# A change to a kernel

A Trainium2 kernel in raw Bass. Each change is traced through the code before it is run; then its result is given, and at the end why.

## The inputs

From the reference program:

~~~python
D_MODEL = 1024
BATCH = 1
SEQ = 512
DEPTH = 2
DEC_BATCH = 1
DEC_SEQ = 64
PAST_LEN = 512
CHUNK = 64
NORM_EPS = 1e-6
GLA_HEADS = 4
GLA_DV = D_MODEL // 2 // GLA_HEADS
GLA_DK = GLA_DV // 2
GLA_K = GLA_HEADS * GLA_DK
GLA_V = GLA_HEADS * GLA_DV
GLA_LR = 16
GLA_GATE_NORMALIZER = 16.0
RWKV_N = 64
RWKV_C = D_MODEL // 2
RWKV_HEADS = RWKV_C // RWKV_N
RWKV_W_LR = 64
RWKV_A_LR = 64
RWKV_G_LR = 128
RWKV_GN_EPS = 64e-5
GLA_COLS = 2 * GLA_K + 2 * GLA_V + GLA_LR
RWKV_COLS = 3 * RWKV_C + RWKV_W_LR + RWKV_A_LR + RWKV_G_LR
IN_COLS = GLA_COLS + RWKV_COLS
MIX_WIDTH = GLA_V + RWKV_C
D_FF = 2816
CONV_W = 3
kernel_name = 'hymba_gla_rwkv7_convffn_stream_step'
_drawn_inputs = setup_inputs
def setup_inputs(seed: int = 0) -> dict:
    key = jax.random.key(seed)
    ks = jax.random.split(key, 30)
    f32 = jnp.float32
    def nrm(k, shape, s):
        return jax.random.normal(k, shape, f32) * s
    return {
        'x_prompt': nrm(ks[0], (BATCH, SEQ, D_MODEL), 1.0),
        'x_sample': nrm(ks[1], (DEC_BATCH, DEC_SEQ, D_MODEL), 1.0),
        'state_gla': nrm(ks[2], (DEPTH, DEC_BATCH, GLA_HEADS, GLA_DK, GLA_DV), 0.1),
        'state_rwkv': nrm(ks[3], (DEPTH, DEC_BATCH, RWKV_HEADS, RWKV_N, RWKV_N), 0.1),
        'state_rwkv_shift': nrm(ks[4], (DEPTH, DEC_BATCH, RWKV_COLS), 1.0),
        'cache_ffn_conv': nrm(ks[5], (DEPTH, DEC_BATCH, CONV_W - 1, D_FF), 1.0),
        'norm_mix': 1.0 + nrm(ks[6], (DEPTH, D_MODEL), 0.02),
        'w_in': nrm(ks[7], (DEPTH, D_MODEL, IN_COLS), D_MODEL ** -0.5),
        'gla_gate_w2': nrm(ks[8], (DEPTH, GLA_LR, GLA_K), GLA_LR ** -0.5),
        'gla_gate_b': nrm(ks[9], (DEPTH, GLA_K), 0.1),
        'gla_norm_w': 1.0 + nrm(ks[10], (DEPTH, GLA_DV), 0.02),
        'rwkv_mu': jax.random.uniform(ks[11], (DEPTH, RWKV_COLS), f32),
        'rwkv_w0': nrm(ks[12], (DEPTH, RWKV_C), 0.5),
        'rwkv_w2': nrm(ks[13], (DEPTH, RWKV_W_LR, RWKV_C), 0.1),
        'rwkv_a0': nrm(ks[14], (DEPTH, RWKV_C), 0.1),
        'rwkv_a2': nrm(ks[15], (DEPTH, RWKV_A_LR, RWKV_C), 0.1),
        'rwkv_g2': nrm(ks[16], (DEPTH, RWKV_G_LR, RWKV_C), RWKV_G_LR ** -0.5),
        'rwkv_k_k': 0.85 + nrm(ks[17], (DEPTH, RWKV_C), 0.05),
        'rwkv_k_a': 1.0 + nrm(ks[18], (DEPTH, RWKV_C), 0.05),
        'rwkv_r_k': nrm(ks[19], (DEPTH, RWKV_HEADS, RWKV_N), 0.1),
        'rwkv_ln_w': 1.0 + nrm(ks[20], (DEPTH, RWKV_C), 0.02),
        'rwkv_ln_b': nrm(ks[21], (DEPTH, RWKV_C), 0.01),
        'w_out': nrm(ks[22], (DEPTH, MIX_WIDTH, D_MODEL), MIX_WIDTH ** -0.5),
        'norm_ffn': 1.0 + nrm(ks[23], (DEPTH, D_MODEL), 0.02),
        'ffn_w_up': nrm(ks[24], (DEPTH, D_MODEL, 2 * D_FF), D_MODEL ** -0.5),
        'ffn_conv_w': nrm(ks[25], (DEPTH, CONV_W, D_FF), CONV_W ** -0.5),
        'ffn_conv_b': nrm(ks[26], (DEPTH, D_FF), 0.01),
        'ffn_w_down': nrm(ks[27], (DEPTH, D_FF, D_MODEL), D_FF ** -0.5),
        'norm_final': 1.0 + nrm(ks[28], (D_MODEL,), 0.02),
    }
def setup_inputs(seed=0):
    import zlib
    import numpy as np
    out = dict(_drawn_inputs(seed))
    spreads = {}
    factors = {'gla_norm_w': 4.079,
     'rwkv_k_k': 14.052,
     'rwkv_ln_w': 5.299,
     'rwkv_ln_b': 21.455,
     'ffn_conv_b': 6.909,
     'norm_final': 7.498}
    for name, (base, spread) in spreads.items():
        noise = np.random.default_rng([zlib.crc32(name.encode()), seed]).standard_normal(out[name].shape)
        drawn = base * np.exp(spread * noise) if base else spread * noise
        out[name] = __import__('jax').numpy.asarray(drawn.astype(out[name].dtype))
    for name, factor in factors.items():
        out[name] = (out[name] * factor).astype(out[name].dtype)
    return out
~~~

## The kernel

This version passes the check below. Parts that the changes do not touch are left out, as marked.

~~~python
from contextlib import ExitStack
import concourse.bass as bass
from concourse import mybir
F32 = mybir.dt.float32
F32R = mybir.dt.float32r
BF16 = mybir.dt.bfloat16
ALU = mybir.AluOpType
ACT = mybir.ActivationFunctionType
P = 128
D = 1024
SEQ = 512
DEC = 64
DEPTH = 2
TOK = SEQ + DEC
C = 64
HT = TOK // 2
NCH = TOK // C
KT = D // P
# ... lines 19 to 22 left out
NP = RC // P
GLA_COLS = 2 * GK + 2 * GV + 16
RWKV_COLS = 3 * RC + 256
RT = RWKV_COLS // P
# ... lines 27 to 31 left out
FT = F // P // HALVES
# ... lines 33 to 37 left out
ROWS_A, ROWS_B = {}, {}
# ... lines 39 to 44 left out
NA = _n
# ... lines 46 to 50 left out
PAIRS = dict(rwkv=0, gla=RT // 2, out=RT // 2 + GT // 2, ffn=RT // 2 + GT // 2 + KT // 2)
FFN_PAIRS = FT + KT // 2
# ... lines 53 to 66 left out
PRE_DV = ["zc", "zg", "lr", "kk0", "kk1", "cum0", "kk2", "cum1", "kk3", "cum2", "cum3", "nl0", "nm0", "nl1", "nm1", "mx0",
# ... lines 68 to 75 left out
PE_F = ["gram", "tok", "L1A", "L1B", "L2A", "L2B", "L3A", "L3B", "L4A", "L4B", "L5A", "L5B"]
# ... lines 77 to 101 left out
def program(nc, x_prompt, x_sample, state_gla, state_rwkv, state_rwkv_shift, cache_ffn_conv,
# ... lines 103 to 106 left out
    with ExitStack() as ctx:
        def sb(name, shape, dt=F32, scope=ctx):
            return scope.enter_context(nc.sbuf_tensor(name, shape, dt))
        def sem(name):
            return ctx.enter_context(nc.semaphore(name))
        x = sb("x", [P, KT, TOK])
        ident = sb("ident", [P, P])
# ... lines 114 to 125 left out
        rows_g = sb("rows_g", [(2 * DEPTH + 1) * KT, P])
        gains = sb("gains", [P, (2 * DEPTH + 1) * KT])
        nrs = sb("nrs", [P, TOK])
        tsum = sb("tsum", [P, 5])
        trs = sb("trs", [P, 5])
        one_mu = sb("one_mu", [P, RT])
        scal = sb("scal", [P, 3])
# ... lines 133 to 143 left out
        raw = [sb(f"raw{s}", [P, FT * P]) for s in range(2)]
        whi = [sb(f"whi{s}", [P, FT * P], F32R) for s in range(2)]
        wlo = [sb(f"wlo{s}", [P, FT * P], F32R) for s in range(2)]
# ... lines 147 to 154 left out
        staged = flat[:, 0:3 * NP * C].rearrange("p (a h t) -> p a h t", a=3, h=NP)
# ... lines 156 to 172 left out
        tok = [cut([P, 2, 3, 2, C]) for _ in range(2)]
# ... lines 174 to 202 left out
        with ExitStack() as s2:
            xin = sb("xin", [P, 5, D], scope=s2)
        yout = xin
        RW = sb("RW", [P, RT + 2 * NP, TOK])
        R, KK, KA = RW[:, 0:RT], RW[:, RT:RT + NP], RW[:, RT + NP:RT + 2 * NP]
        cum = sb("cum", [P, NP, NCH * CP])
        G = sb("G", [P, GT, TOK])
        cg = sb("cg", [P, 2, NCH * CP])
# ... lines 211 to 213 left out
        PS = [ctx.enter_context(nc.psum_tensor(f"ps{i}", [P, 1024], F32)) for i in range(4)]
        def bank(b):
            return PS[b // 2][:, 512 * (b % 2):512 * (b % 2) + 512]
        gr = [bank(0), bank(1)]
        tk = [bank(2), bank(3)]
        zb, gb, pb = bank(4), bank(6), bank(7)
# ... lines 220 to 231 left out
        def pcol(name, j=0, n=1):
            at, _ = ROWS_A[name] if name in ROWS_A else (NA + ROWS_B[name][0], 0)
            return par[:, at + j:at + j + n]
        def gain(c, k):
            at = c // 2 + (c % 2) * DEPTH if c < 2 * DEPTH else 2 * DEPTH
            return gains[:, at * KT + k:at * KT + k + 1]
        x_loaded = [sem(f"x_loaded{b}") for b in range(5)]
        t_sum, t_rs, t_diag, t_wide = sem("t_sum"), sem("t_rs"), sem("t_diag"), sem("t_wide")
        rows_loaded = sem("rows_loaded")
        small_loaded = sem("small_loaded")
        wlr_loaded, wlr_scaled = sem("wlr_loaded"), sem("wlr_scaled")
        states_loaded = sem("states_loaded")
        w_loaded = [sem(f"w_loaded{s}") for s in range(2)]
        w_hi = [sem(f"w_hi{s}") for s in range(2)]
        w_lo = [sem(f"w_lo{s}") for s in range(2)]
        tile_done = [sem(f"tile_done{s}") for s in range(2)]
        psum_free = [sem(f"psum_free{s}") for s in range(2)]
# ... lines 249 to 254 stand in the diff
        n_acc = sem("n_acc")
        n_sum = sem("n_sum")
        n_rs = sem("n_rs")
        n_t = sem("n_t")
        gains_loaded, gains_turned, gains_ready = sem("gains_loaded"), sem("gains_turned"), sem("gains_ready")
        n_hi = sem("n_hi")
        n_lo = sem("n_lo")
        r_scaled, r_own, r_pad, r_out = sem("r_scaled"), sem("r_own"), sem("r_pad"), sem("r_out")
        silu_done = sem("silu_done")
        pre_pe = sem("pre_pe")
        pre_act = sem("pre_act")
        pre_dve = sem("pre_dve")
        st_pe = sem("st_pe")
        st_dve = sem("st_dve")
        pe_f, ac_f, dv_f, po_f = sem("pe_f"), sem("ac_f"), sem("dv_f"), sem("po_f")
# ... lines 270 to 274 left out
        po_s = sem("po_s")
# ... lines 276 to 287 left out
        def pre(order, l, name):
            return l * len(order) + order.index(name) + 1
        def nth(order, n, name):
            return n * len(order) + order.index(name) + 1
# ... lines 292 to 297 left out
        BLOCKS = [(0, DEC)] + [(DEC + P * b, P) for b in range(SEQ // P)]
        @block.sync
        def _(sp):
            def load(s, k, dst, src):
                sp.wait_ge(w_lo[s], k)
                sp.dma_start(dst, src).then_inc(w_loaded[s], 16)
            def in_tile(l, s, k, col):
                load(s, k, raw[s][:, 0:KT * P].rearrange("p (k m) -> p k m", m=P),
                     w_in[l].rearrange("(k p) c -> p k c", p=P)[:, :, bass.ds(col, P)])
            def x_block(b):
                t0, w = BLOCKS[b]
                src = x_sample[0] if b == 0 else x_prompt[0, t0 - DEC:t0 - DEC + w, :]
# ... lines 310 to 316 left out
            for l in range(0, DEPTH):
# ... lines 318 to 387 left out
                for g, (sh, co) in enumerate(((shift_s, conv_s), (shift_p, conv_p))):
# ... lines 389 to 393 left out
            for n in range(len(Y_ACT)):
                for done, (b, half) in ((y_act, Y_ACT[n]), (y_dve, Y_DVE[n])):
                    t0, w = BLOCKS[b]
                    cc = slice(half * HALF, (half + 1) * HALF)
                    dst = y_sample[0, :, cc] if b == 0 else y_prompt[0, t0 - DEC:t0 - DEC + w, cc]
# ... lines 399 to 401 left out
            sp.wait_ge(stored, 64 * DEPTH)
            sp.wait_ge(states_out, 128 * DEPTH)
        @block.gpsimd
        def _(po):
            e = nc.gpsimd
            n = 0
            def const(ins):
# ... lines 409 to 411 left out
                po.wait_ge(consts, n)
# ... lines 413 to 415 left out
            const(e.memset(ident[:, :], 1.0))
            keep(ident[:, :], [[1, P]], 0, -1)
            keep(ident[:, :], [[-1, P]], 0, 1)
            for j, value in enumerate((EPS, 10 * LN2, GN_EPS)):
                const(e.memset(scal[:, j:j + 1], value))
            const(e.memset(mean128[:, :], 1.0 / 128))
            const(e.memset(tsum[:, :], 1.0))
# ... lines 423 to 431 left out
            def masks(hp):
                h = slice(64 * hp, 64 * hp + 64)
# ... lines 434 to 441 left out
                for m, step, sign in ((m_bd, -1, 1), (m_be, 1, -1)):
                    own = m[h, :]
                    keep(own, [[step, C]], -1, sign)
                    v = own.rearrange("p (b j) -> p b j", j=32)
                    keep(v, [[-32, 2], [0, 32]], 0, 1)
                    keep(v, [[32, 2], [0, 32]], 31, -1)
            def split(s, k, width):
                po.wait_ge(w_hi[s], k + 1)
                e.tensor_tensor(wlo[s][:, 0:width], raw[s][:, 0:width], whi[s][:, 0:width].bitcast(F32),
                                ALU.subtract).then_inc(w_lo[s], 1)
            def spare_split(k):
                po.wait_ge(w_hi[0], k + 1)
                e.tensor_tensor(spare_lo[:, :], raw[0][:, 0:KT * P], spare_hi[:, :].bitcast(F32),
                                ALU.subtract).then_inc(w_lo[0], 1)
            masks(0)
# ... lines 457 to 463 stand in the diff
                    po.wait_ge(pre_act, pre(PRE_AC, l, f"bi{p}"))
                    for b in range(2):
                        e.tensor_tensor(rest_lo[b], G[:, 8 + p, b * HT:(b + 1) * HT], rest_hi[b].bitcast(F32),
                                        ALU.subtract).then_inc(po_b, 1)
                for it in range(1 if l == 0 else 0, RT // 2):
                    for s in range(2):
                        split(s, turn(s, l, PAIRS["rwkv"] + it), KT * P)
                for it in range(0, GT // 2):
                    for s in range(2):
# ... lines 473 to 478 stand in the diff
                    n = l * NCH + j
                    for X, N in ((0, "A"), (1, "B")):
                        po.wait_ge(dv_f, nth(DV_F, n, "E"))
                        e.tensor_tensor(DET[1][:, X, :, 1, :], DET[0][:, X, :, 0, :],
                                        ident2[:, :].unsqueeze(1).broadcast_to([P, 2, C]), ALU.add).then_inc(po_f, 1)
                def group(g):
                    c0, w = GROUPS[g][0] * C, GROUPS[g][1] * C
                    return l * len(GROUPS) + g, slice(c0, c0 + w)
                def finish_o(g):
                    m, cc = group(g)
                    po.wait_ge(silu_done, (l + 1) * NP)
                    po.wait_ge(dv_o, l * len(GROUPS) + g + 1)
                    e.tensor_tensor(G[:, 4:8, cc], G[:, 4:8, cc], G[:, 8:12, cc], ALU.mult).then_inc(po_o, 1)
                def finish_y(g):
                    m, cc = l * N_Y + g, group(g)[1]
                    po.wait_ge(pre_act, pre(PRE_AC, l, "g3"))
                    po.wait_ge(dv_y, nth(DV_Y, m, "yn3"))
# ... lines 496 to 511 stand in the diff
                        stage(i + 2)
                    if i >= 1 and i % 2 == 1:
                        finish_o(i // 2)
                        if i >= 3:
                            finish_y(i // 2 - 1)
                spare_split(turn(0, l, PAIRS["out"] + 1))
                split(1, turn(1, l, PAIRS["out"] + 1), KT * P)
                for it in range(2, KT // 2):
                    for s in range(2):
                        split(s, turn(s, l, PAIRS["out"] + it), KT * P)
                for h in range(0, HALVES):
                    for it in range(0, FT):
                        for s in range(2):
                            split(s, turn(s, l, PAIRS["ffn"] + h * FFN_PAIRS + it), KT * P)
                    for it in range(0, KT // 2):
                        for s in range(2):
                            split(s, turn(s, l, PAIRS["ffn"] + h * FFN_PAIRS + FT + it), FT * P)
        @block.tensor
        def _(pe):
# ... lines 531 to 548 left out
            def passes(s, hi, lo, kt, kts, spare=False):
                wh = (spare_hi if spare else whi[s])[:, kt * P:(kt + 1) * P]
                wl = (spare_lo if spare else wlo[s])[:, kt * P:(kt + 1) * P]
                for lhsT, rhs, a, z in ((wh, hi[:, kt], kt == 0, False), (wh, lo[:, kt], False, False),
                                        (wl, hi[:, kt], False, kt == kts - 1)):
                    mm = both(PS[s], lhsT, rhs, a, z)
                return mm
            def dense(s, k, hi, lo, kts, ready=None, first=0, step=1, spare=False):
                pe.wait_ge(w_lo[s], k + 1)
                pe.wait_ge(psum_free[s], k)
                for kt in range(kts):
                    if ready is not None:
                        pe.wait_ge(ready, first + step * (kt + 1))
# ... lines 562 to 577 stand in the diff
                    pe.wait_ge(t_diag, b + 1)
                    for t in range(t0, t0 + w, C):
                        mm = e.matmul(PS[2][:, t:t + C], mean128[0:w, :], diag[0:w, b, t - t0:t - t0 + C], start=True, stop=True)
                mm.then_inc(t_wide, 1)
            def turn_out(b, half):
                t0, w = BLOCKS[b]
                for k in range(KT // 2):
                    mm = e.transpose(bank(UNITS[b, half])[0:w, k * P:(k + 1) * P], xg[:, half * KT // 2 + k, t0:t0 + w],
                                     ident[:, :])
                mm.then_inc(y_turned, 1)
            def norm_sum(c):
                pe.wait_ge(n_acc, c * (KT + 1))
                both(nsum, mean128[:, :], nacc, True, True).then_inc(n_sum, 1)
            for l in range(0, DEPTH):
                dense(0, turn(0, l, PAIRS["rwkv"]), xh, xl, KT, n_lo, l * NORMS * KT)
                pe.wait_ge(rows_loaded, (l + 1) * 16 * N_ROWS)
                if l == 0:
                    pe.wait_ge(gains_ready, 1)
                else:
                    pe.wait_ge(rows_copied, 2 * l)
                e.transpose(PS[3][:, 0:NA], rows_a[:, :], ident[0:NA, 0:NA])
                e.transpose(PS[3][:, NA:NA + NB], rows_b[:, :], ident[0:NB, 0:NB]).then_inc(par_turned, 1)
                if l > 0:
                    norm_sum(l * NORMS)
                def act(name):
                    pe.wait_ge(pre_act, pre(PRE_AC, l, name))
                def dve(name):
                    pe.wait_ge(pre_dve, pre(PRE_DV, l, name))
# ... lines 606 to 609 left out
                for t in range(1, RT):
                    if l == 0 and t == 1:
                        pe.wait_ge(w_lo[1], 1)
# ... lines 613 to 628 left out
                    if 3 <= t < 7:
# ... lines 630 to 637 left out
                        for tt in (slice(0, 512), slice(512, TOK)):
# ... lines 639 to 682 left out
                def front(sem_, order, j, name):
                    pe.wait_ge(sem_, nth(order, l * NCH + j, name))
                back = glas = front
                def gram(j):
# ... lines 687 to 700 left out
                    mm.then_inc(pe_f, 1)
                def tokens(j):
# ... lines 703 to 708 left out
                    mm.then_inc(pe_f, 1)
                def level(j, hp, k):
# ... lines 711 to 732 left out
                    mm.then_inc(pe_f, 1)
# ... lines 734 to 954 left out
                def out_half(s, b, kts):
                    groups = l * len(GROUPS) + (3 if b == 0 else len(GROUPS))
                    if b == 0 and 0 in kts:
                        pe.wait_ge(w_lo[s], turn(s, l, PAIRS["out"]) + 1)
# ... lines 959 to 962 left out
                    own = slice(b * HT, (b + 1) * HT)
# ... lines 964 to 1003 left out
                for h in range(HALVES):
# ... lines 1005 to 1012 left out
                    for it in range(0, KT // 2):
                        for s in range(2):
# ... lines 1015 to 1017 left out
                            if l == DEPTH - 1 and h == 1 and 2 * it + s == KT - 2:
                                pe.wait_ge(rows_copied, 2 * DEPTH)
# ... lines 1020 to 1022 left out
                            if first and h == 1:
                                pe.wait_ge(r_own, (l + 1) * RT * 2)
                                e.transpose(PS[3][0:2 * RT, 0:P], last_rows[:, :, :].rearrange("p a b -> p (a b)"), ident[:, :])
                                e.transpose(PS[3][0:4 * (F // P), P:2 * P],
                                            last_conv[:, :, :].rearrange("p a b -> p (a b)"), ident[:, :])\
                                 .then_inc(rows_turned, 1)
            c = DEPTH * NORMS - 1
            pe.wait_ge(n_acc, (c + 1) * (KT + 1))
            pe.wait_ge(psum_free[1], turn(1, DEPTH - 1, PAIRS["ffn"] + (HALVES - 1) * FFN_PAIRS + FT + KT // 2))
            for b, (t0, w) in enumerate(BLOCKS):
                mm = e.matmul(bank(3)[:, b:b + 1], nacc[:, t0:t0 + P], mean128[:, 0:1], start=True, stop=True)
# ... lines 1034 to 1043 left out
        def _(ac):
            e = nc.scalar
            def norm(c):
                ac.wait_ge(n_sum, c)
                e.activation(by_half(nrs[:, :]), acc(nsum), ACT.Ln, scale=1.0 / KT, bias=scal[:, 0:1])\
                 .then_inc(n_rs, 1)
                ac.wait_ge(n_rs, 2 * c + 1)
                e.activation(nrs[:, :], nrs[:, :], ACT.Exp, scale=-0.5).then_inc(n_rs, 1)
            def split(s, k, width=KT * P):
                ac.wait_ge(w_loaded[s], 16 * k + 16)
                e.activation(whi[s][:, 0:width], raw[s][:, 0:width], ACT.Copy).then_inc(w_hi[s], 1)
            def tile(s, k, width=KT * P):
                ac.wait_ge(tile_done[s], k + 1)
                if width:
                    split(s, k + 1, width)
            def scaled_hi(c, k):
                e.activation(xh[:, k, :], x[:, k, :], ACT.Copy, scale=gain(c, k)).then_inc(n_hi, 1)
# ... lines 1061 to 1064 left out
            def spare_split(k):
                ac.wait_ge(w_loaded[0], 16 * k + 16)
                e.activation(spare_hi[:, :], raw[0][:, 0:KT * P], ACT.Copy).then_inc(w_hi[0], 1)
            def added(l, pair, c, width, after, rows=False, ready=False):
                for k in range(KT):
                    s, it = k % 2, k // 2
                    own = turn(s, l, pair + it)
                    ac.wait_ge(tile_done[s], own + 1)
                    nxt = width if k < KT - 2 else after
                    if nxt and k < KT - 1 and not (ready and k == 0):
                        split(s, own + 1, nxt)
                    if c is not None:
                        ac.wait_ge(psum_free[s], own + 1)
                        if c < 2 * DEPTH:
                            scaled_hi(c, k)
                        else:
                            square(c, k)
                            e.activation(xg[:, k, :], x[:, k, :], ACT.Copy, scale=gain(c, k)).then_inc(n_t, 1)
                    if nxt and k == KT - 1:
                        split(s, own + 1, nxt)
                    if c is not None and c < 2 * DEPTH:
                        square(c, k)
                    if rows and k == 2:
                        ac.wait_ge(rows_turned, l + 1)
                        ac.wait_ge(stored, l * 64)
                        e.activation(rowout[0:2 * RT, 0, :], PS[3][0:2 * RT, 0:P], ACT.Copy).then_inc(rows_copied, 1)
                        e.activation(rowout[0:4 * (F // P), 1, :], PS[3][0:4 * (F // P), P:2 * P], ACT.Copy)\
                         .then_inc(rows_copied, 1)
            ac.dma_start(rows_g[0:DEPTH * KT, :], norm_mix.rearrange("l (k p) -> (l k) p", p=P)).then_inc(gains_loaded, 16)
            ac.dma_start(rows_g[DEPTH * KT:2 * DEPTH * KT, :], norm_ffn.rearrange("l (k p) -> (l k) p", p=P))\
# ... lines 1095 to 1115 stand in the diff
            e.activation(nrs[:, :], PS[2][:, 0:TOK], ACT.Copy).then_inc(n_rs, 2)
            for l in range(0, DEPTH):
                def pe_(name):
                    ac.wait_ge(pre_pe, pre(PRE_PE, l, name))
                def dve(name):
                    ac.wait_ge(pre_dve, pre(PRE_DV, l, name))
                def mine(name):
                    ac.wait_ge(pre_act, pre(PRE_AC, l, name))
                def cells(ap):
                    return ap.rearrange("p (c t) -> p c t", t=CP)[:, :, 1:CP]
                def decays(p):
                    if p == 0:
                        dve("cum3")
                    e.activation(pair3(T[p][:, 0:TOK]), cells(cum[:, p, :]), ACT.Exp, scale=KAPPA).then_inc(pre_act, 1)
                    mine(f"pi{p}")
                    e.activation(cum[:, p, :], cum[:, p, :], ACT.Exp, scale=-KAPPA).then_inc(pre_act, 1)
                def round_rows(p, ready, name, free):
# ... lines 1133 to 1138 left out
                    for b, part in enumerate("hi"):
                        e.activation(rest_hi[b], G[:, 8 + p, b * HT:(b + 1) * HT], ACT.Copy).then_inc(pre_act, 1)
                ac.wait_ge(tile_done[0], turn(0, l, PAIRS["rwkv"]) + 1)
                split(0, turn(0, l, PAIRS["rwkv"]) + 1)
                if l > 0:
                    norm(l * NORMS)
                for t in range(0, RT):
# ... lines 1146 to 1153 left out
                    e.activation(T[2 + s][:, 0:TOK], T[s][:, 1:1 + TOK], ACT.Copy, scale=one_mu[:, j:j + 1]).then_inc(r_own, 1)
                    e.activation(last_rows[:, :, j:j + 1], T[s][:, 64:TOK + 1:SEQ].unsqueeze(2), ACT.Copy).then_inc(r_own, 1)
# ... lines 1156 to 1161 left out
                    if 3 <= t < 7:
# ... lines 1163 to 1166 left out
                        e.activation(cells(cum[:, p, :]), pair3(PS[2][:, 0:TOK]), ACT.Sigmoid,
                                     bias=pcol("w0", p)).then_inc(pre_act, 1)
                        pe_(f"a{p}")
                        e.activation(KA[:, p, :], PS[3][:, 0:TOK], ACT.Sigmoid, bias=pcol("a0", p)).then_inc(pre_act, 1)
# ... lines 1171 to 1176 left out
                    if t == 11:
                        for p in range(NP):
                            dve(f"mx{p}")
                            e.activation(G[:, 8 + p, :], G[:, 8 + p, :], ACT.Ln, scale=float(2 ** 26)).then_inc(pre_act, 1)
                    if t == 12:
                        for p in range(NP):
                            mine(f"ln{p}")
                            e.activation(G[:, 8 + p, :], G[:, 8 + p, :], ACT.Exp, scale=-0.5, bias=scal[:, 1:2])\
# ... lines 1185 to 1188 left out
                def copy_gate(p):
                    dve(f"pl{p}")
                    pe_(f"g{p}")
                    e.activation(gate[:, p, :], PS[3][:, 0:TOK], ACT.Copy).then_inc(pre_act, 1)
                def bonus_bias(p):
                    dve(f"bv{p}")
                    e.activation(T[p][:, 0:TOK], T[p][:, 0:TOK], ACT.Identity, bias=pcol("ln_b", p)).then_inc(pre_act, 1)
                for t in range(0, GT):
                    s = t % 2
                    tile(s, turn(s, l, PAIRS["gla"] + t // 2))
                    if t == 0:
# ... lines 1200 to 1202 left out
                        for q in range(2):
                            dve(f"az{q}")
                            e.activation(G[:, 5 + 2 * q, :], G[:, 5 + 2 * q, :], ACT.Exp, scale=-1.0).then_inc(pre_act, 1)
# ... lines 1206 to 1208 left out
                    if t == 2:
                        for q in range(2):
                            mine(f"ez{q}")
                            e.activation(G[:, 5 + 2 * q, :], G[:, 5 + 2 * q, :], ACT.Ln, bias=1.0).then_inc(pre_act, 1)
                    if t in (4, 5):
                        q = t - 4
                        dve(f"sc{q}")
                        e.activation(pair3(Ei[:, q, :]), cells(cg[:, q, :]), ACT.Exp, scale=-1.0 / 16).then_inc(pre_act, 1)
                        mine(f"ei{q}")
                        e.activation(cg[:, q, :], cg[:, q, :], ACT.Exp, scale=1.0 / 16).then_inc(pre_act, 1)
# ... lines 1219 to 1230 left out
                def step(sem_, order, j, name):
                    ac.wait_ge(sem_, nth(order, l * NCH + j, name))
                def copy_tokens(j):
                    step(pe_f, PE_F, j, "tok")
                    e.activation(tok[j % 2].rearrange("p x a h t -> p x (a h t)"),
                                 PS[1].rearrange("p (x n) -> p x n", x=2)[:, :, 0:6 * C], ACT.Copy).then_inc(ac_f, 1)
                def copy_powers(j, hp, k):
                    step(pe_f, PE_F, j, f"L{k}" + "AB"[hp])
                    src = gr[hp][:, 0:4 * C].rearrange("p (x c t) -> p x c t", x=2, c=2)
                    if k < 4:
                        e.activation(DET[k % 2][:, hp, :, 0:3:2, :], src, ACT.Copy).then_inc(ac_f, 1)
                    else:
                        e.activation(DET[k % 2][:, hp, :, 2, :], src[:, :, 1, :], ACT.Copy).then_inc(ac_f, 1)
                def copy_carried(i):
                    if i != 1:
                        step(pe_b, PE_B, i, "Zc")
                        e.activation(Zc.rearrange("p (h x) t -> p h (x t)", h=2),
                                     PS[0].rearrange("p (h n) -> p h n", h=2)[:, :, 0:2 * C], ACT.Copy).then_inc(ac_b, 1)
                def copy_carried_y(i):
                    if i != 1:
                        step(pe_b, PE_B, i, "Yc")
                        e.activation(Yc[:, :, :], pair3(gb[:, 0:4 * C]), ACT.Copy).then_inc(ac_b, 1)
                def copy_back(i, name, dst, src):
                    step(pe_b, PE_B, i, name)
                    e.activation(dst, pair3(src), ACT.Copy).then_inc(ac_b, 3 if i == 1 and name == "Z1" else 1)
# ... lines 1256 to 1258 left out
                def square_o(g):
# ... lines 1260 to 1262 left out
                    for q in ("oE", "oO"):
                        ac.wait_ge(ac_g, nth(AC_G, l * NCH + sum(GROUPS[g]) - 1, q))
# ... lines 1265 to 1282 left out
                def round_stat(name):
# ... lines 1284 to 1289 left out
                    if kind == "m":
                        ac.wait_ge(dv_a, nth(DV_A, l * NCH + sum(GROUPS[g]) - 1, "Y"))
# ... lines 1292 to 1295 left out
                    for b in range(2):
                        src = R[:, 2 * b:2 * b + 2, cc] if kind == "m" else \
                            pair3(SQ[:, int(kind == "o"), b * 2 * w:(b + 1) * 2 * w], w)
                        e.activation(pair3(rest_hi[b][:, 0:2 * w], w), src, ACT.Copy).then_inc(ac_r, 1)
                def log_o(g):
                    m, cc, w = group(g)
                    ac.wait_ge(pe_o, m + 1)
                    e.activation(SQ[:, 1, 0:NP * w], pb[:, 0:NP * w], ACT.Ln, bias=scal[:, 0:1]).then_inc(ac_o, 1)
                def log_y(g):
                    m, cc, w = group_y(g)
                    ac.wait_ge(pe_y, nth(PE_Y, m, "yvar"))
                    e.activation(SQ[:, 0, 0:NP * w], pb[:, 0:NP * w], ACT.Ln, bias=scal[:, 2:3]).then_inc(ac_y, 1)
                def rstd_o(g):
                    m, cc, w = group(g)
                    ac.wait_ge(ac_o, nth(AC_O, m, "oln"))
                    e.activation(SQ[:, 1, 0:NP * w], SQ[:, 1, 0:NP * w], ACT.Exp, scale=-0.5).then_inc(ac_o, 1)
                def rstd_y(g):
                    m, cc, w = group_y(g)
                    ac.wait_ge(ac_y, nth(AC_Y, m, "yln"))
                    e.activation(SQ[:, 0, 0:NP * w], SQ[:, 0, 0:NP * w], ACT.Exp, scale=-0.5).then_inc(ac_y, 1)
                def mixed_o(g):
# ... lines 1317 to 1321 left out
                    e.activation(mh[:, 0:4, cc], G[:, 4:8, cc], ACT.Copy).then_inc(mo_hi, 1)
                def mixed_y(g):
# ... lines 1324 to 1328 left out
                    e.activation(mh[:, 4:8, cc], R[:, 0:4, cc], ACT.Copy).then_inc(my_hi, 1)
# ... lines 1330 to 1332 left out
                def log_chunk(name, src, dst):
                    ac.wait_ge(pe_e, nth(PE_E, l, "v" + name))
                    e.activation(dst, pair3(src), ACT.Ln, bias=scal[:, 2:3]).then_inc(ac_e, 1)
                for i in range(-1, LAST):
# ... lines 1337 to 1372 left out
                    e.activation(gtok[:, :], gb[:, 0:6 * C], ACT.Copy).then_inc(ac_g, 1)
# ... lines 1374 to 1381 left out
                    for hp in range(2):
                        e.activation(G[:, 4 + hp:7 + hp:2, bass.ds(j * C, C)], pair3((zb, gb)[hp][:, 0:2 * C]), ACT.Copy)\
# ... lines 1384 to 1390 left out
                seventh, eighth = slice((LAST - 1) * C, LAST * C), slice(LAST * C, TOK)
# ... lines 1392 to 1404 left out
                e.activation(stat[:, :], stat[:, :], ACT.Exp, scale=-0.5).then_inc(ac_e, 1)
# ... lines 1406 to 1410 left out
                split(0, turn(0, l, PAIRS["ffn"]) + 1)
                norm(l * NORMS + 1)
                def widen_tile(h, it, next_width):
# ... lines 1414 to 1421 left out
                    e.activation(cv[:, :], up[:, 0:2 + TOK], ACT.Identity, scale=pcol("conv_w", f), bias=pcol("conv_b", f))\
# ... lines 1423 to 1427 left out
                    e.activation(HH(it), hf[:, :], ACT.Copy).then_inc(f_hi, 1)
                def HH(it):
                    return hh[:, it, :] if isinstance(it, int) else hh[:, bass.ds(it, 1), :].squeeze(1)
                for h in range(HALVES):
# ... lines 1432 to 1435 left out
                    added(l, PAIRS["ffn"] + h * FFN_PAIRS + FT, (l + 1) * NORMS if last_half else None, FT * P,
                          0 if last_half and l == DEPTH - 1 else KT * P, last_half)
            c = DEPTH * NORMS
            ac.wait_ge(y_sum, 1)
            e.activation(trs[:, :], bank(3)[:, 0:5], ACT.Ln, scale=1.0 / KT, bias=scal[:, 0:1]).then_inc(y_rs, 1)
            ac.wait_ge(y_rs, 1)
            e.activation(trs[:, :], trs[:, :], ACT.Exp, scale=-0.5).then_inc(y_rs, 1)
            ac.wait_ge(y_rs, 2)
            for unit in Y_ACT:
                (b, half), (t0, w) = unit, BLOCKS[unit[0]]
                ac.wait_ge(y_turned, list(UNITS).index(unit) + 1)
                e.activation(yout[0:w, b, half * HALF:(half + 1) * HALF], bank(UNITS[unit])[0:w, :], ACT.Copy,
                             scale=trs[0:w, b:b + 1]).then_inc(y_act, 1)
# ... lines 1449 to 1459 stand in the diff
                e.scalar_tensor_tensor(out=xl[:, k, :], in0=x[:, k, :], scalar=gain(c, k),
                                       in1=xh[:, k, :].bitcast(F32), op0=ALU.mult, op1=ALU.subtract).then_inc(n_lo, 1)
            def clear_squares():
                e.memset(nacc, 0.0).then_inc(n_acc, 1)
            def add_square(c, k, s):
                dv.wait_ge(n_sq, (c - 1) * KT + k + 1)
                dv.wait_ge(n_acc, (c - 1) * (KT + 1) + k + 1)
                e.scalar_tensor_tensor(out=nacc, in0=nacc, scalar=1.0, in1=nsq[s], op0=ALU.mult, op1=ALU.add).then_inc(n_acc, 1)
# ... lines 1468 to 1473 stand in the diff
            dv.wait_ge(consts, N_CONSTS)
            for l in range(0, DEPTH):
                dv.wait_ge(par_turned, l + 1)
                e.tensor_copy(par[:, :], PS[3][:, 0:NA + NB]).then_inc(par_ready, 1)
                dv.wait_ge(par_ready, l * 4 + 1)
                e.tensor_scalar(one_ka[:, :], pcol("k_a", 0, NP), -1.0, 1.0, ALU.mult, ALU.add).then_inc(par_ready, 1)
                e.tensor_scalar(r_k64[:, :], pcol("r_k", 0, NP), 64.0, None, ALU.mult).then_inc(par_ready, 1)
                e.tensor_scalar(one_mu[:, :], pcol("mu", 0, RT), -1.0, 1.0, ALU.mult, ALU.add).then_inc(par_ready, 1)
                mu, shift = ROWS_A["mu"][0], ROWS_A["shift"][0]
                def pe_(name):
                    dv.wait_ge(pre_pe, pre(PRE_PE, l, name))
                def act(name):
                    dv.wait_ge(pre_act, pre(PRE_AC, l, name))
                def mine(name):
                    dv.wait_ge(pre_dve, pre(PRE_DV, l, name))
                e.memset(cum[:, :, :].rearrange("p a (c t) -> p a c t", t=CP)[:, :, :, 0], 0.0).then_inc(pre_dve, 1)
                e.memset(cg[:, :, :].rearrange("p a (c t) -> p a c t", t=CP)[:, :, :, 0], 0.0).then_inc(pre_dve, 1)
                at = l * KT
                dv.wait_ge(wlr_loaded, 16 * (l + 1))
                e.tensor_tensor(wlr[:, :, 0:LR], wlr[:, :, 0:LR],
                                gains[:, at:at + KT].unsqueeze(2).broadcast_to([P, KT, LR]), ALU.mult).then_inc(wlr_scaled, 1)
                def cells(ap):
                    return ap.rearrange("p (c t) -> p c t", t=CP)[:, :, 1:CP]
                def low_rank():
                    pe_("lr")
                    e.tensor_tensor(by_half(G[:, 7, :]), acc(PS[2]), by_half(nrs[:, :]), ALU.mult).then_inc(pre_dve, 1)
# ... lines 1500 to 1519 left out
                def key(p):
                    row_of(4 + p)
                    e.tensor_scalar(KK[:, p, :], R[:, 4 + p, :], pcol("k_k", p), None, ALU.mult).then_inc(pre_dve, 1)
                def decay_sum(p):
                    act(f"w{p}")
                    mine("zc")
                    e.tensor_tensor_scan(cum[:, p, :], restart[:, :], cum[:, p, :], 0.0, ALU.mult, ALU.add)\
                     .then_inc(pre_dve, 1)
                def key_norm(p):
                    pe_(f"n{p}")
                    e.tensor_scalar(by_half(G[:, 8 + p, :]), acc(PS[2 + p % 2]), 1e-24 / 64, None, ALU.max)\
                     .then_inc(pre_dve, 1)
                def key_rest(p):
                    act(f"ni{p}")
                    for b in range(2):
                        e.tensor_tensor(rest_lo[b], G[:, 8 + p, b * HT:(b + 1) * HT], rest_hi[b].bitcast(F32),
                                        ALU.subtract).then_inc(pre_dve, 1)
                def scale_key(p):
                    act(f"a{p}")
                    e.tensor_scalar(G[:, p, :], KA[:, p, :], pcol("k_a", p), one_ka[:, p:p + 1], ALU.mult, ALU.add)\
                     .then_inc(pre_dve, 1)
                    mine(f"ka{p}")
                    e.scalar_tensor_tensor(out=R[:, 4 + p, :], in0=R[:, 4 + p, :], scalar=1.0, in1=G[:, p, :],
                                           op0=ALU.mult, op1=ALU.mult).then_inc(pre_dve, 1)
                def nk(p):
                    act(f"kn{p}")
                    e.scalar_tensor_tensor(out=KK[:, p, :], in0=KK[:, p, :], scalar=1.0, in1=G[:, 8 + p, :],
                                           op0=ALU.mult, op1=ALU.mult).then_inc(pre_dve, 1)
                def b_vector(p):
                    mine(f"nk{p}")
                    e.scalar_tensor_tensor(out=KA[:, p, :], in0=KK[:, p, :], scalar=1.0, in1=KA[:, p, :],
                                           op0=ALU.mult, op1=ALU.mult).then_inc(pre_dve, 1)
                def rk(p):
                    row_of(p)
                    mine(f"b{p}")
                    e.scalar_tensor_tensor(out=G[:, 8 + p, :], in0=R[:, p, :], scalar=r_k64[:, p:p + 1], in1=R[:, 4 + p, :],
                                           op0=ALU.mult, op1=ALU.mult).then_inc(pre_dve, 1)
                def b_tilde(p):
                    act(f"pi{p}")
                    mine(f"b{p}")
                    e.scalar_tensor_tensor(out=KA[:, p, :], in0=KA[:, p, :], scalar=1.0, in1=T[p][:, 0:TOK],
                                           op0=ALU.mult, op1=ALU.mult).then_inc(pre_dve, 1)
                def k_tilde(p):
                    mine(f"rk{p}")
                    e.scalar_tensor_tensor(out=R[:, 4 + p, :], in0=R[:, 4 + p, :], scalar=1.0, in1=T[p][:, 0:TOK],
                                           op0=ALU.mult, op1=ALU.mult).then_inc(pre_dve, 1)
                def a_tilde(p):
                    act(f"pp{p}")
                    v = cum[:, p, :].rearrange("p (c t) -> p c t", t=CP)
                    e.scalar_tensor_tensor(out=pair3(KK[:, p, :]), in0=pair3(KK[:, p, :]), scalar=-1.0,
                                           in1=v[:, :, 0:C], op0=ALU.mult, op1=ALU.mult).then_inc(pre_dve, 1)
                def r_tilde(p):
                    e.scalar_tensor_tensor(out=pair3(R[:, p, :]), in0=pair3(R[:, p, :]), scalar=1.0, in1=cells(cum[:, p, :]),
                                           op0=ALU.mult, op1=ALU.mult).then_inc(pre_dve, 1)
                def last_decays(p):
                    e.tensor_copy(Plast[:, p, :], cum[:, p, C::CP]).then_inc(pre_dve, 1)
                def logits(q):
                    z, az = G[:, 4 + 2 * q, :], G[:, 5 + 2 * q, :]
                    pe_(f"l{q}")
                    e.tensor_scalar(z, PS[2 + q][:, 0:TOK], pcol("gate_b", q), None, ALU.add).then_inc(pre_dve, 1)
                    mine(f"z{q}")
                    e.scalar_tensor_tensor(out=az, in0=z, scalar=-1.0, in1=z, op0=ALU.mult, op1=ALU.max)\
                     .then_inc(pre_dve, 1)
                def gate_sums():
                    for q in range(2):
                        act(f"lz{q}")
                        e.scalar_tensor_tensor(out=cells(cg[:, q, :]), in0=pair3(G[:, 4 + 2 * q, :]), scalar=0.0,
                                               in1=pair3(G[:, 5 + 2 * q, :]), op0=ALU.min, op1=ALU.subtract)\
                         .then_inc(pre_dve, 1)
                    for q in range(2):
                        mine(f"cg{q}")
                        e.tensor_tensor_scan(cg[:, q, :], restart[:, :], cg[:, q, :], 0.0, ALU.mult, ALU.add)\
                         .then_inc(pre_dve, 1)
                def bonus(p):
                    pe_(f"b{p}")
                    mine(f"kt{p}")
                    e.tensor_tensor(by_half(T[p][:, 0:TOK]), acc(PS[2]), by_half(R[:, 8 + p, :]), ALU.mult)\
                     .then_inc(pre_dve, 1)
                def gla_scaled(q):
# ... lines 1599 to 1601 left out
                    e.scalar_tensor_tensor(out=pair3(G[:, q, :]), in0=pair3(G[:, q, :]), scalar=0.125, in1=cells(cg[:, q, :]),
                                           op0=ALU.mult, op1=ALU.mult).then_inc(pre_dve, 1)
                    e.scalar_tensor_tensor(out=G[:, 2 + q, :], in0=G[:, 2 + q, :], scalar=1.0, in1=Ei[:, q, :],
                                           op0=ALU.mult, op1=ALU.mult).then_inc(pre_dve, 1)
                    e.tensor_copy(EgL[:, q, :], cg[:, q, C::CP]).then_inc(pre_dve, 1)
# ... lines 1607 to 1686 left out
                def step(sem_, order, j, name):
                    dv.wait_ge(sem_, nth(order, l * NCH + j, name))
                def mask_inverse(j):
                    step(pe_f, PE_F, j, "gram")
                    det = DET[0].rearrange("p h x c t -> p (h x) c t")
                    e.tensor_tensor(det[:, :, 0, :], PS[0].rearrange("p (a b t) -> p a b t", a=4, b=2)[:, :, 0, C:2 * C],
                                    m_be[:, :].unsqueeze(1).broadcast_to([P, NP, C]), ALU.mult).then_inc(dv_f, 1)
                    e.tensor_tensor(DET[0][:, :, :, 2, :],
                                    PS[1].rearrange("p (h n) -> p h n", h=2)[:, :, 6 * C:8 * C]
                                    .rearrange("p h (x t) -> p h x t", x=2),
                                    m_bd[:, :].unsqueeze(1).unsqueeze(1).broadcast_to([P, 2, 2, C]), ALU.mult).then_inc(dv_f, 1)
# ... lines 1698 to 1743 left out
                def mask_scores(j):
                    step(pe_g, PE_G, j, "scores")
                    e.tensor_tensor(scm[:, :, :], pair3(gb[:, 384:512]),
                                    m_gram[:, 0, 0:C].unsqueeze(1).broadcast_to([P, 2, C]), ALU.mult).then_inc(dv_g, 1)
# ... lines 1748 to 1769 left out
                def stat_rest(name):
# ... lines 1771 to 1773 left out
                    for b in range(2):
                        src = R[:, 2 * b:2 * b + 2, cc] if kind == "m" else \
                            pair3(SQ[:, int(kind == "o"), b * 2 * w:(b + 1) * 2 * w], w)
                        e.tensor_tensor(pair3(rest_lo[b][:, 0:2 * w], w), src, pair3(rest_hi[b][:, 0:2 * w], w).bitcast(F32),
                                        ALU.subtract).then_inc(dv_r, 1)
# ... lines 1779 to 1790 left out
                def mixed_o(g):
                    m, cc, w = group(g)
                    dv.wait_ge(mo_hi, m + 1)
                    e.tensor_tensor(ml[:, 0:4, cc], G[:, 4:8, cc], mh[:, 0:4, cc].bitcast(F32), ALU.subtract).then_inc(mo_lo, 1)
                def mixed_y(g):
                    m, cc, w = group(g)
                    dv.wait_ge(my_hi, m + 1)
                    e.tensor_tensor(ml[:, 4:8, cc], R[:, 0:4, cc], mh[:, 4:8, cc].bitcast(F32), ALU.subtract).then_inc(my_lo, 1)
# ... lines 1799 to 1908 left out
                def widen(h):
                    for it in range(0, FT):
                        t = (l * HALVES + h) * FT + it
                        f = h * FT + it
                        t0, t1 = (turn(s, l, PAIRS["ffn"] + h * FFN_PAIRS + it) + 1 for s in range(2))
# ... lines 1914 to 1919 left out
                        dv.wait_ge(tile_done[0], t0)
# ... lines 1921 to 1927 left out
                        dv.wait_ge(psum_free[0], t0)
                        for r in range(2):
                            e.tensor_copy(last_conv[:, r:4:2, f:f + 1], up[:, 64 + r:580:SEQ + 2].unsqueeze(2)).then_inc(f_dve, 1)
# ... lines 1931 to 1978 left out
~~~

## The check

Each version is built for the chip and then run in the instruction-level simulator with its race detector on. The run must end, and the outputs must be finite and agree with the reference within bounds. A version can fail by a data race, a semaphore race, a deadlock, NaN or inf, wrong values, a read of memory that it has not written, or a refusal by the build. The simulator fills memory that was never written with NaN and refuses most reads of bytes that still belong to an earlier tile.

## Change 1, to the kernel above

~~~diff
--- before.py
+++ after.py
@@ -249,6 +249,7 @@
         consts = sem("consts")
         x_turned = sem("x_turned")
         x_copied = sem("x_copied")
+        x_half = sem("x_half")
         par_turned = sem("par_turned")
         par_ready = sem("par_ready")
         n_sq = sem("n_sq")
@@ -457,7 +458,6 @@
             split(0, 0, KT * P)
             po.wait_ge(w_lo[0], 1)
             masks(1)
-            split(1, 0, KT * P)
             assert n == N_CONSTS, n
             for l in range(0, DEPTH):
                 def bonus_rest(p):
@@ -473,6 +473,16 @@
                         split(s, turn(s, l, PAIRS["gla"] + it), KT * P)
                         if 2 * it + s in (3, 5, 8, 11):
                             bonus_rest((3, 5, 8, 11).index(2 * it + s))
+                def stage(j):
+                    cc = slice(j * C, (j + 1) * C)
+                    if j == 0:
+                        for name in ("kt3", "bt3", "ke1"):
+                            po.wait_ge(pre_dve, pre(PRE_DV, l, name))
+                    else:
+                        po.wait_ge(pe_f, nth(PE_F, l * NCH + j - 1, "tok"))
+                    e.tensor_copy(staged[:, 0], KA[:, :, cc]).then_inc(po_s, 1)
+                    e.tensor_copy(staged[:, 1:3].rearrange("p a h t -> p (a h) t"), R[:, 4:12, cc]).then_inc(po_s, 1)
+                stage(0)
                 for s in range(2):
                     split(s, turn(s, l, PAIRS["out"]), KT * P)
                 def start_inverse(j):
@@ -496,16 +506,6 @@
                     e.tensor_tensor(R[:, 0:4, cc], R[:, 0:4, cc], BV[:, :, cc], ALU.add).then_inc(po_y, 1)
                     po.wait_ge(po_y, nth(PO_Y, l * (N_Y - 1) + g, "yb"))
                     e.tensor_tensor(R[:, 0:4, cc], R[:, 0:4, cc], gate[:, :, cc], ALU.mult).then_inc(po_y, 1)
-                def stage(j):
-                    cc = slice(j * C, (j + 1) * C)
-                    if j == 0:
-                        for name in ("kt3", "bt3", "ke1"):
-                            po.wait_ge(pre_dve, pre(PRE_DV, l, name))
-                    else:
-                        po.wait_ge(pe_f, nth(PE_F, l * NCH + j - 1, "tok"))
-                    e.tensor_copy(staged[:, 0], KA[:, :, cc]).then_inc(po_s, 1)
-                    e.tensor_copy(staged[:, 1:3].rearrange("p a h t -> p (a h) t"), R[:, 4:12, cc]).then_inc(po_s, 1)
-                stage(0)
                 for i in range(-1, LAST):
                     start_inverse(i + 1)
                     if i < LAST - 1:
@@ -562,16 +562,24 @@
                     mm = passes(s, hi, lo, kt, kts, spare)
                 mm.then_inc(tile_done[s], 1)
             pe.wait_ge(consts, N_IDENT)
-            pe.wait_ge(gains_loaded, 48)
-            e.transpose(PS[3][:, 0:(2 * DEPTH + 1) * KT], rows_g[:, :], ident[0:(2 * DEPTH + 1) * KT, 0:(2 * DEPTH + 1) * KT])\
-             .then_inc(gains_turned, 1)
+            def keep_warm(n):
+                for _ in range(n):
+                    e.matmul(bank(7)[:, 0:2 * P], ident[:, :], ident[:, :].unsqueeze(1).broadcast_to([P, 2, P]),
+                             start=True, stop=True)
             for b, (t0, w) in enumerate(BLOCKS):
+                if b in (0, 3):
+                    keep_warm(3 if b == 0 else 2)
+                if b == 1:
+                    pe.wait_ge(gains_loaded, 48)
+                    e.transpose(PS[3][:, 0:(2 * DEPTH + 1) * KT], rows_g[:, :], ident[0:(2 * DEPTH + 1) * KT, 0:(2 * DEPTH + 1) * KT])\
+                     .then_inc(gains_turned, 1)
                 pe.wait_ge(x_loaded[b], 16)
                 if b >= 3:
                     pe.wait_ge(x_copied, b - 2)
                 for k in range(KT):
                     mm = e.transpose(PS[b % 3][:, k * P:k * P + w], xin[0:w, b, k * P:(k + 1) * P], ident[0:w, 0:w])
                 mm.then_inc(x_turned, 1)
+            keep_warm(2)
             def spread_rstd():
                 pe.wait_ge(consts, N_EARLY)
                 for b, (t0, w) in enumerate(BLOCKS):
@@ -1095,21 +1103,34 @@
               .then_inc(gains_loaded, 16)
             ac.dma_start(rows_g[2 * DEPTH * KT:, :], norm_final.rearrange("(k p) -> k p", p=P)).then_inc(gains_loaded, 16)
             ac.wait_ge(consts, N_EARLY)
-            for b, (t0, w) in enumerate(BLOCKS):
-                if b == 3:
-                    split(0, 0)
+            def sum_squares(b):
+                t0, w = BLOCKS[b]
                 ac.wait_ge(x_loaded[b], 16)
                 if b > 0:
                     ac.wait_ge(t_sum, b)
                 e.activation(flat[0:w, 0:D], xin[0:w, b, :], ACT.Square, accum_out=tsum[0:w, b:b + 1]).then_inc(t_sum, 1)
-            ac.wait_ge(t_sum, len(BLOCKS))
-            e.activation(trs[:, :], tsum[:, :], ACT.Ln, scale=1.0 / D, bias=scal[:, 0:1]).then_inc(t_rs, 1)
+            def copy_half(b):
+                t0, w = BLOCKS[b]
+                ac.wait_ge(x_turned, b + 1)
+                e.activation(x[:, KT // 2:KT, t0:t0 + w],
+                             PS[b % 3][:, 512:1024].rearrange("p (k t) -> p k t", t=P)[:, :, 0:w], ACT.Copy)\
+                 .then_inc(x_half, 1)
+            for b in range(3):
+                sum_squares(b)
+            split(0, 0)
+            sum_squares(3)
+            copy_half(3)
+            copy_half(4)
             ac.wait_ge(gains_ready, 1)
             ac.wait_ge(x_copied, len(BLOCKS))
             for k in range(KT):
+                if k == KT // 2:
+                    ac.wait_ge(x_half, 2)
                 scaled_hi(0, k)
-                if k == 1:
-                    split(1, 0)
+            split(1, 0)
+            sum_squares(4)
+            ac.wait_ge(t_sum, len(BLOCKS))
+            e.activation(trs[:, :], tsum[:, :], ACT.Ln, scale=1.0 / D, bias=scal[:, 0:1]).then_inc(t_rs, 1)
             ac.wait_ge(t_rs, 1)
             e.activation(trs[:, :], trs[:, :], ACT.Exp, scale=-0.5).then_inc(t_rs, 1)
             ac.wait_ge(t_wide, 1)
@@ -1449,11 +1470,13 @@
         @block.vector
         def _(dv):
             e = nc.vector
-            dv.wait_ge(gains_turned, 1)
-            e.tensor_copy(gains[:, :], PS[3][:, 0:(2 * DEPTH + 1) * KT]).then_inc(gains_ready, 1)
             for b, (t0, w) in enumerate(BLOCKS):
+                if b == 2:
+                    dv.wait_ge(gains_turned, 1)
+                    e.tensor_copy(gains[:, :], PS[3][:, 0:(2 * DEPTH + 1) * KT]).then_inc(gains_ready, 1)
+                own = KT if b < 3 else KT // 2
                 dv.wait_ge(x_turned, b + 1)
-                e.tensor_copy(x[:, :, t0:t0 + w], PS[b % 3][:, :].rearrange("p (k t) -> p k t", t=P)[:, :, 0:w])\
+                e.tensor_copy(x[:, 0:own, t0:t0 + w], PS[b % 3][:, 0:own * P].rearrange("p (k t) -> p k t", t=P)[:, :, 0:w])\
                  .then_inc(x_copied, 1)
             def scaled_lo(c, k):
                 dv.wait_ge(n_hi, c * KT + k + 1)
@@ -1468,6 +1491,9 @@
             dv.wait_ge(x_copied, len(BLOCKS))
             for k in range(KT):
                 scaled_lo(0, k)
+            dv.wait_ge(w_hi[1], 1)
+            e.tensor_tensor(wlo[1][:, 0:KT * P], raw[1][:, 0:KT * P], whi[1][:, 0:KT * P].bitcast(F32),
+                            ALU.subtract).then_inc(w_lo[1], 1)
             dv.wait_ge(t_rs, 2)
             for b in range(len(BLOCKS)):
                 e.tensor_scalar(diag[:, b, :], ident[:, :], trs[:, b:b + 1], 128.0, ALU.mult, ALU.mult).then_inc(t_diag, 1)
~~~

### Trace

1. The diff, hunk by hunk:
 - A semaphore `x_half` is added.
 - Pool loses `split(1, 0, KT * P)`.
 - Pool's `stage` and `stage(0)` move ahead of the two `PAIRS["out"]` splits.
 - PE gains `keep_warm` (bank 7, columns 0:256). The gains transpose (PS[3], 0:40) moves inside the block loop to b == 1.
 - ACT's prologue is reordered. It copies the upper half of x for blocks 3 and 4, and delays `split(1, 0)` and `sum_squares(4)` past the eight `scaled_hi`.
 - DVE moves the gains copy to b == 2 and copies only k 0:4 for blocks 3 and 4.
 - DVE takes over the wlo[1] subtraction for load 0.

2. `keep_warm`. It reads `ident`, and `pe.wait_ge(consts, N_IDENT)` stands ahead of it. The output is 256 fp32 columns, 1 KiB, inside 2 KiB bank 7. The moving operand is [P, 2, P] with a zero step in a later dimension and dim 0 on the partitions, so it also has 256 elements. Both operands are plain fp32, as in the existing mean128 matmuls. Each call has start=True, so no stale accumulation is read. The gains result sits in PS[3][:, 0:40], bank 6. Is a bank shared while DVE copies gains? The calls at b == 3 and after the loop write bank 7 and the copy reads bank 6: distinct banks, and the Trainium skill's PSUM page makes the collision per bank and quadrant. Later users of bank 7 come after these writes in PE program order, and that page says matmul writes land in issue order.

3. Gains chain. PE at b == 1 waits for gains_loaded 48, from the three ACT-queue DMAs issued before ACT's first wait. DVE at b == 2 waits for gains_turned 1 and copies. Could this form a cycle? PE at b = 0, 1, 2 needs nothing from DVE. At b = 3 it needs x_copied >= 1 and at b = 4 >= 2, both reached before DVE's b == 2 wait. No cycle. The first parameter transpose into PS[3] still waits for gains_ready 1.

4. The split x copy, by hand.
 - Block 0: w = 64, PS[0], DVE copies all eight k.
 - Block 2: PS[2], own = 8.
 - Block 3: PS[0]. DVE takes columns 0:512, bank 0, into x[:, 0:4]. ACT takes 512:1024, bank 1, into x[:, 4:8].
 - Block 4: the same with banks 2 and 3.
 Shapes are [P, 4, 128] on both sides. The two engines use different banks and disjoint x columns. ACT's waits are x_turned 4 and 5; x_half ends at 2. PE's rewrite of PS[0] at block 3 waits for x_copied 1, whose copy was full-width. PS[1] at block 4 is the same with 2.

5. Who reads x[:, 4:8]? ACT waits for x_copied 5 before k = 0 and x_half 2 before k = 4, so `scaled_hi(0, 4)` sees both writers. DVE's `scaled_lo(0, 4)` waits for n_hi 5, an increment issued after ACT's x_half wait. For k < 4 only DVE wrote, and ACT has x_copied 5. Closed for these two readers.

6. PSUM reuse after `copy_half`. Does dense(0) overwrite bank 1 while ACT still reads it? Its first matmul waits for n_lo 1. That comes from `scaled_lo(0, 0)`, after n_hi 1, from `scaled_hi(0, 0)`, which ACT issues after both copies. The x_half wait is only at k == 4, so for kt = 0 the order rests on ACT's queue. The PSUM page calls the ScalarE queue strict FIFO, and the read precedes the completion of a later ACT instruction. The skill's warning concerns a same-engine read after a write; here the older access is a PSUM read and the later instruction carries the cross-engine signal. The second tile's PS[1] waits for w_lo[1], whose DVE increment follows w_hi[1], after x_half 2. This closes, with k = 0 the thinner case.

7. Ownership of w_lo[1]. DVE waits for w_hi[1] >= 1 and subtracts raw[1] minus whi[1] over 1024 columns, the arithmetic Pool did. raw[1] is loaded: ACT's `split(1, 0)` waits for w_loaded[1] 16 first. Can Pool's next increment meet the first wait? Pool's it = 1 split waits for w_hi[1] 2. ACT makes that only after tile_done[1] 1, which needs PE past w_lo[1] 1, so DVE's increment is first. Sync's reload waits for w_lo[1] 1 and cannot overwrite raw[1] early. Closed.

8. Late statistics. `sum_squares(b)` waits for t_sum b: 0, 1, 2, then 3, and 4 after `split(1, 0)`. `ac.wait_ge(t_sum, 5)` precedes the Ln. xin shares bytes with the later RW. Does a writer reach those bytes before the delayed read of block 4? DVE's writes to RW follow its t_rs 2 wait, after t_sum 5. PE's last xin reads are covered by x_turned 5, which DVE waited for. ACT's own later writes follow the t_sum wait. The scratch `flat[0:w, 0:1024]` is now written during `scaled_lo` and dense(0); its allocation is left out, so no alias with xl or the weights can be shown.

9. Pool without the removed split. Its masks still bring n to N_CONSTS. DVE waits for N_CONSTS before the layer loop, and the Pool path no longer depends on w_hi[1] there. Nothing is lost.

10. Earlier `stage(0)`. It reads KA and R[:, 4:12] under kt3, bt3 and ke1, unchanged waits. Does ke1 need the out splits? The key rows come from GLA tiles, whose splits and all four `bonus_rest` calls Pool has already issued (at 3, 5, 8, 11). ACT's out split waits on tile_done of GLA tiles, not on Pool's out splits. No cycle is visible. It writes staged, flat columns 0:768, without first passing w_hi for out. What that wait also ordered would matter only if another buffer shared those columns; lines 147 to 172 hold the layout and are left out. Nothing printed places T or rest_lo there. Its reader counts stay: po_s gets two increments per stage, and stages 1 onwards follow in the same order.

11. Weighing. No fault follows from the printed lines. The riskiest new access is ACT's read of bank 1 in `copy_half` against dense(0), ordered by ACT's FIFO through n_hi and n_lo, with x read under `ac.wait_ge(x_half, 2)`. The remaining doubt is the hidden layout of flat, against the earlier `stage(0)` and later `sum_squares(4)`. The forecast is a pass.

Verdict before the run: it passes the check (chance of passing: 77 in 100).

### Result

The version passed the check. It also gave the right result on a Trainium2 chip.

## Why change 1 passed

A near version failed with a data race:

~~~text
RaceCondition: Single-core race (core 0)
READ(x) without proper synchronization with prior op WRITE(x) which is Activation instruction #9, but this READ is only synchronized with Activation instructions through #6.
Prior Instruction I-16652 : ACT Activation wait:S[x_turned]>=4 out=[dt.float32@x_set+2624:[[4608, 128], [576, 4], [1, 128]]] in=[dt.float32@ps0_set+512:[[1024, 128], [1, 512]], 0, 1, 0] func=ActivationFunctionType.Copy 
Current Instruction I-16661 : ACT Activation out=[dt.float32r@xh_set+2304:[[4608, 128], [1, 576]]] in=[dt.float32@x_set+2304:[[4608, 128], [1, 576]], 0, dt.float32@gains_set+4:[[40, 128], [1, 1]], 0] func=ActivationFunctionType.Copy  update:S[n_hi]++1
~~~

From that version to this one:

~~~diff
--- before.py
+++ after.py
@@ -250,4 +250,5 @@
         x_turned = sem("x_turned")
         x_copied = sem("x_copied")
+        x_half = sem("x_half")
         par_turned = sem("par_turned")
         par_ready = sem("par_ready")
@@ -1113,5 +1114,6 @@
                 ac.wait_ge(x_turned, b + 1)
                 e.activation(x[:, KT // 2:KT, t0:t0 + w],
-                             PS[b % 3][:, 512:1024].rearrange("p (k t) -> p k t", t=P)[:, :, 0:w], ACT.Copy)
+                             PS[b % 3][:, 512:1024].rearrange("p (k t) -> p k t", t=P)[:, :, 0:w], ACT.Copy)\
+                 .then_inc(x_half, 1)
             for b in range(3):
                 sum_squares(b)
@@ -1123,4 +1125,6 @@
             ac.wait_ge(x_copied, len(BLOCKS))
             for k in range(KT):
+                if k == KT // 2:
+                    ac.wait_ge(x_half, 2)
                 scaled_hi(0, k)
             split(1, 0)
~~~

The change makes ACT both a writer and a reader of x. `copy_half(3)` and `copy_half(4)` write `x[:, KT // 2:KT, ...]`, and `scaled_hi(0, k)` for k = 4 to 7 reads those bytes on the same queue. `ac.wait_ge(x_copied, len(BLOCKS))` covers only DVE's copies. What orders ACT's own copies is `.then_inc(x_half, 1)` on each, with `ac.wait_ge(x_half, 2)` at `k == KT // 2`.

The near version lacks exactly these lines. Its message names the pair: the write I-16652, waiting for `S[x_turned]>=4`, at x offset 2624 (4·576 + 64 + 256, block 3), and the read I-16661 at offset 2304 = 4·576, which is `scaled_hi(0, 4)`. The read is synchronized with Activation only through #6, while the write is #9.

The message shows that on ACT a same-engine read after a write needs a wait or an explicit drain between them. The Trainium skill's VectorE page measures stale same-engine reads on DVE, and one case of a ScalarE accumulator output used as the next op's `scale`; a stale read of this particular pair on the chip was not run.

DVE's `scaled_lo(0, 4)` is covered too: it waits for n_hi 5, whose increment comes after ACT's wait.

The trace in hindsight. Step 5 decided it: it asks who reads x[:, 4:8] and closes ACT's reads with x_half 2, the line the near version lacks. Step 10 is right that "ACT's out split waits on tile_done of GLA tiles, not on Pool's out splits": `tile(s, k)` waits for tile_done and then splits for k + 1, and PE raises that tile_done only after `pe.wait_ge(w_lo[s], k + 1)`, which rests on Pool's GLA splits. Those precede `stage(0)`, so no cycle follows. Step 6 rests the reuse of bank 1 on ACT's FIFO; the checker accepted that order. Steps 8 and 10 left the layout of flat open on left-out lines; the pass settles that for the simulator, and the chip run gave the right result.

To carry over. When a copy is moved onto the engine that later reads its result, check that a wait that covers that copy, or an explicit drain, stands before the first read, because a wait on another engine's counter does not cover the engine's own write unless that other engine had waited for the write before raising the counter.
